# A change to a kernel

A Trainium2 kernel in raw Bass. Each change is traced through the code before it is run; then its result is given, and at the end why.

## The inputs

From the reference program:

~~~python
D_MODEL = 1024
BATCH = 1
SEQ = 512
DEPTH = 2
N_A_LAYERS = DEPTH // 2
N_B_LAYERS = DEPTH - N_A_LAYERS
HEAD_DIM = 64
MIX_WIDTH = D_MODEL
MEM_HEADS = 4
MEM_WIDTH = MEM_HEADS * HEAD_DIM
MAIN_WIDTH = MIX_WIDTH - MEM_WIDTH
CHUNK = 128
A_GROUPS = 6
A_GROUP_DIM = MAIN_WIDTH // A_GROUPS
FOX_HEADS = MAIN_WIDTH // HEAD_DIM
Q_BLOCK = 128
N_MEM = 256
D_FF = -(-8 * D_MODEL // (3 * 256)) * 256
RMS_EPS = 1e-6
LN_EPS = 1e-5
FORGET_BIAS = 4.0
DEPTH_2 = 1
GRID_W = 64
CTX_LEN = 256
RWKV_WIDTH = 512
RWKV_HEAD = 64
RWKV_HEADS = RWKV_WIDTH // RWKV_HEAD
DECAY_LORA = 32
AAA_LORA = 32
GATE_LORA = 96
DIFF_WIDTH = D_MODEL - RWKV_WIDTH
DIFF_HEAD = 64
DIFF_HEADS = DIFF_WIDTH // (2 * DIFF_HEAD)
D_FF_2 = 2816
CONV_W = 3
ROPE_THETA = 10000.0
NORM_EPS = 1e-6
LN_X_EPS = 64e-5
SUBLN_EPS = 1e-5
ATTN_SCALE = DIFF_HEAD ** -0.5
RWKV_COLS = 3 * RWKV_WIDTH + DECAY_LORA + AAA_LORA + GATE_LORA
DIFF_QK = DIFF_HEADS * 2 * DIFF_HEAD
DIFF_V = DIFF_HEADS * 2 * DIFF_HEAD
def setup_inputs(seed=0):
    out = dict(first_inputs(seed))
    for name, value in second_inputs(seed + 1).items():
        if name != "x":
            out[name + "_2"] = value
    return out
def setup_inputs(seed=0):
    import zlib
    import numpy as np
    out = dict(_drawn_inputs(seed))
    spreads = {}
    factors = {'ln_mem': 5.145,
     'ln_v_b': 5.96,
     'b_forget': 28.248,
     'b_mod_2': 3.492,
     'g_pre_mix_2': 6.924,
     'g_post_mix_2': 8.0,
     'g_pre_ffn_2': 5.818,
     'g_post_ffn_2': 8.0,
     'w2_fwd_2': 43.373,
     'a0_fwd_2': 8.0,
     'a2_fwd_2': 5.32,
     'w2_bwd_2': 41.506,
     'a0_bwd_2': 8.0,
     'a2_bwd_2': 5.351,
     'k_a_2': 2.724,
     'r_k_2': 3.559,
     'ln_x_w_2': 200.0,
     'ln_x_b_2': 200.0,
     'lam_q1_2': 8.0,
     'lam_k1_2': 8.0,
     'lam_q2_2': 39.027,
     'lam_k2_2': 8.0,
     'subln_w_2': 200.0,
     'ffn_conv_b_2': 8.0,
     'ln_shared': 5.384,
     'c_ctx_2': 2.803,
     'w0_fwd_2': 6.923,
     'w0_bwd_2': 6.378,
     'k_k_2': 44.321}
    for name, (base, spread) in spreads.items():
        noise = np.random.default_rng([zlib.crc32(name.encode()), seed]).standard_normal(out[name].shape)
        drawn = base * np.exp(spread * noise) if base else spread * noise
        out[name] = jnp.asarray(drawn.astype(out[name].dtype))
    for name, factor in factors.items():
        out[name] = (out[name] * factor).astype(out[name].dtype)
    return out
~~~

## The kernel

This version passes the check below. Parts that the changes do not touch are left out, as marked.

~~~python
from contextlib import ExitStack
import numpy as np
import concourse.bass as bass
from concourse import mybir
F32 = mybir.dt.float32
ALU = mybir.AluOpType
ACT = mybir.ActivationFunctionType
AX_X = mybir.AxisListType.X
P = 128
D = 1024
KD = D // P
S = 512
NM = 256
NC_CTX = 256
D_FF = 2816
KF = D_FF // P
MAIN = 768
# ... lines 18 to 31 left out
O_SML = O_MOD + 256
# ... lines 33 to 50 left out
        self.eng, self.sem, self.count, self.per, self.i, self.k = eng, sem, 0, 0, None, 0
    def link(self, ins):
        ins.then_inc(self.sem, 1)
        if self.i is None:
            self.count += 1
            self.eng.wait_ge(self.sem, self.count)
        else:
            self.k += 1
            self.eng.wait_ge(self.sem, self.i * self.per + (self.count + self.k))
# ... lines 60 to 92 left out
def view(M, off, *dims):
    n = int(np.prod(dims))
    v = M[:, off:off + n]
    if len(dims) == 1:
        return v
    names = "abcde"[:len(dims)]
    return v.rearrange("p (" + " ".join(names) + ") -> p " + " ".join(names),
                       **{c: d for c, d in zip(names[1:], dims[1:])})
# ... lines 101 to 108 left out
    M = k.M
# ... lines 110 to 113 left out
    M = k.M
# ... lines 115 to 129 left out
        mm = pe.transpose(bank[:, j * P:(j + 1) * P], b, k.ident)
# ... lines 131 to 133 left out
        M, a = k.M, k.a
# ... lines 135 to 177 left out
        self.before, k.outs = k.outs, k.outs + KD * len(outs)
# ... lines 179 to 221 left out
        mm = pe.matmul(out[r, :], k.means[:, 0:32], sq[:, t * P:(t + 1) * P], start=start, stop=stop)
# ... lines 223 to 225 left out
        mm = pe.matmul(out[:, t * P:(t + 1) * P], k.ident[:, 32 * t:32 * t + 1].broadcast_to([P, P]), root, start=True, stop=True)
# ... lines 227 to 263 left out
        mm = column_sums(k, pe, j.sums, j.sq[:, (n - 1) % 2, :], False, n == KD - 1)
# ... lines 265 to 267 left out
    act.activation(j.root, j.sums, ACT.Sqrt, bias=k.eps).then_inc(j.rooted, 1)
# ... lines 269 to 277 left out
    for what, c in UPDATE_ORDER:
# ... lines 279 to 313 left out
        self.before, k.outs = k.outs, k.outs + KD * len(outs)
# ... lines 315 to 330 left out
        mm = column_sums(k, pe, j.sums, j.sq[:, c % SQUARES, :], c == 0, c == KD - 1)
# ... lines 332 to 346 left out
class Phase:
# ... lines 348 to 351 left out
    def steps(self, engine):
        step = {"sync": self.sync, "tensor": self.tensor, "vector": self.vector, "scalar": self.scalar, "pool": self.pool}[engine]
# ... lines 354 to 356 left out
def block_feature(pe, bank, w, c0, m, rhs, kc, k0=0, start=True, stop=True):
    for q in range(kc):
        mm = pe.matmul(bank, w[:, q, c0:c0 + m], rhs(k0 + q), start=start and q == 0, stop=stop and q == kc - 1)
# ... lines 360 to 368 left out
    def block(self, k, pe, bank, w, rhs, settled=True):
# ... lines 370 to 377 left out
        mm = pe.matmul(bank, act_chunk(q), w[:, q, :], start=q == 0, stop=q == kc - 1)
    return mm
def build(nc, a, out, stop=None, consts=None):
    k = Kit()
    k.a = a
    with ExitStack() as ctx:
        k.M = ctx.enter_context(nc.sbuf_tensor("sbuf", [P, WORDS], F32))
        k.psum = ctx.enter_context(nc.psum_tensor("psum", [P, 8 * 512], F32))
        k.bank = [k.psum[:, 512 * i:512 * (i + 1)] for i in range(8)]
        names = []
        def sem(name):
            names.append(name)
            return ctx.enter_context(nc.semaphore(name))
        k.sem = sem
        M = k.M
        k.ident = M[:, O_CST:O_CST + P]
# ... lines 394 to 402 left out
        k.turned, k.turn_read, k.out_sent, k.half_done = sem("turned"), sem("turn_read"), sem("out_sent"), sem("half_done")
# ... lines 404 to 491 left out
A_QM = A_VM + 2 * NM
A_V = A_QM + 2 * S
A_K = A_V + 4 * MAIN
assert A_K + 6 * S <= A_SCR
A_Q = A_Y
A_NEGC = A_Y + 6 * S
A_WS = A_Y
A_BC = A_Y + 2 * 6 * P
A_PT = A_A
A_PR = A_TMP
A_SP = A_K + 6 * S
assert A_SP + 2 * S <= A_SCR
def norm_phase(k, name, pre, post, fills=None):
    first, second, last = (fills.steps("tensor") if fills else []) + [None] * (0 if fills else 3)
# ... lines 506 to 548 left out
def mem_projection(k, L):
    t0 = k.plan
# ... lines 551 to 556 left out
    def keys(k, pe):
# ... lines 558 to 581 left out
def input_projection_a(k, aside, lead):
    t0 = k.plan
    k.plan += 7
    M = k.M
    A, U, V, QM = view(M, A_A, KD, S), view(M, A_B, 6, S), view(M, A_V, 4, MAIN), view(M, A_QM, 2, S)
    T = view(M, A_K, 4, 4, N2)
    turned = [T[:, n] for n in range(4)]
# ... lines 589 to 591 left out
    first = k.seven_inputs
# ... lines 593 to 596 left out
    units = [Unit(2, [A], turned, first, feature(U, 4))]
# ... lines 598 to 681 left out
def spatial_prepare(k):
    M = k.M
    V, WS, BC = view(M, A_V, 4, MAIN), view(M, A_WS, 12, P), view(M, A_BC, 3, MAIN)
    turned, st = k.sem("ws_turned"), k.sem("v_stats")
# ... lines 686 to 717 left out
def spatial_gate(k):
    M = k.M
    V, WS, BC, U, MIX = (view(M, A_V, 4, MAIN), view(M, A_WS, 12, P), view(M, A_BC, 3, MAIN), view(M, A_B, 6, S),
# ... lines 721 to 731 left out
    def vector(k, dve):
        for g in range(6):
            dve.wait_ge(mixed, g + 1)
            bias = BC[:, 2:3, g * P:(g + 1) * P].broadcast_to([P, 4, P])
# ... lines 736 to 743 left out
def attention_output(k, L, w, post, between=None):
    M = k.M
# ... lines 746 to 748 left out
    scored, maxed, raised, _, turned, copied, halved, valued, inverted, spread, spread_read, taken = (
# ... lines 750 to 753 left out
    units = [(c, i) for c in range(pairs) for i in range(4)]
    N, NF = 4 * pairs, 4 * fox
    u0, c0, f0 = k.attention_count["copied"], k.attention_count["valued"], k.attention_count["halved"]
# ... lines 757 to 762 left out
    t0 = k.plan
# ... lines 764 to 767 left out
    Q, K, V = view(M, A_Q, 6, S), view(M, A_K, 6, S), view(M, A_V, 4, MAIN)
    QM, KM, VM = view(M, A_QM, 2, S), view(M, A_KM, 2, NM), view(M, A_VM, 2, NM)
    NEGC, MIX, Y = view(M, A_NEGC, S), view(M, A_MIX, KD, S), view(M, A_Y, KD, S)
    PT, PTM, PR, SP = view(M, A_PT, 2, 8, S), view(M, A_PT, 2, 4, S), view(M, A_PR, 4, S), view(M, A_SP, 2, S)
    top, total, scale = view(M, O_SML, 4), view(M, O_SML + 4, 4, 4), view(M, O_SML + 20, 4, 4)
    half = lambda h: slice(64 * h, 64 * h + 64)
    keys = lambda n: P * (units[n][1] + 1) if n < NF else NM
    bank_of = lambda b: k.bank[b if b < 6 else b - 6]
    def score(n, h):
        return (k.bank[2 * ((n + 1) % 2) + h] if n < NF else k.bank[4 + h])[:, :keys(n)]
# ... lines 778 to 791 left out
    def scores(pe, n):
        c, i = units[n]
        if n < NF:
            if n >= 2:
                pe.wait_ge(raised, by_head(n - 2, 1))
        elif n > NF:
            pe.wait_ge(raised, by_head(n - 1, 1))
        elif fox:
            pe.wait_ge(copied, by_unit(n - 1))
            pe.wait_ge(halved, f0 + n)
        for h in range(2):
            rows = half(h)
            q, key = (Q[rows, c, i * P:(i + 1) * P], K[rows, c, :keys(n)]) if n < NF else \
                (QM[rows, c - fox, i * P:(i + 1) * P], KM[rows, c - fox, :])
            mm = pe.matmul(score(n, h), q, key, start=True, stop=n >= NF)
            if n >= NF:
                mm.then_inc(scored, 1)
        if n >= NF:
            return
        if n == 0:
            pe.wait_ge(k.bf_in, 32)
        for h in range(2):
            rows = slice(64 * h, 64 * h + 12)
            head = 64 * h + 2 * c + h
            pe.matmul(score(n, h), k.ident[rows, head:head + 1].broadcast_to([12, P]), NEGC[rows, :keys(n)], start=False, stop=False)
        for h in range(2):
            pe.matmul(score(n, h)[:, i * P:], k.ident, k.causal, start=False, stop=True).then_inc(scored, 1)
    def turns(pe, n):
        c, i = units[n]
        if n >= NF:
            if n % 4 == 0 and c > fox:
                pe.wait_ge(spread_read, by_pair(c - 1))
            elif n > NF:
                pe.wait_ge(copied, by_unit(n - 1))
            elif fox:
                pe.wait_ge(taken, by_pair(c - 1))
        for h in range(2):
            pe.wait_ge(raised, by_head(n, h))
            if 1 <= n < NF:
                pe.wait_ge(*((halved, f0 + n) if h else (copied, by_unit(n - 1))))
            for j in range(keys(n) // P):
                mm = pe.transpose(turned_keys(n, h)[:, j * P:(j + 1) * P], raised_rows(n, h)[:, j * P:(j + 1) * P], k.ident)
            mm.then_inc(turned, 1)
    def values(pe, c):
# ... lines 836 to 847 left out
        mm.then_inc(valued, 1)
# ... lines 849 to 856 left out
    def tensor(k, pe):
# ... lines 858 to 868 left out
        early = iter([(b, q) for q in range(6) for b in range(4)])
# ... lines 870 to 907 left out
    def vector(k, dve):
        def maximum(n):
            for h in range(2):
                t = top[:, 2 * (n % 2) + h:2 * (n % 2) + h + 1]
                dve.wait_ge(scored, by_head(n, h))
                k.dve.link(dve.tensor_reduce(t, score(n, h), AX_X, ALU.max))
                dve.tensor_scalar(t, t, -factor, None, ALU.mult).then_inc(maxed, 1)
        def copy(n):
            c, i = units[n]
            dve.wait_ge(turned, by_head(n, 1))
            if c >= 2:
                dve.wait_ge(valued, by_pair(c - 2))
            dve.tensor_copy(PT[:, c % 2, 4:4 + i + 1, i * P:(i + 1) * P],
                            turned_keys(n, 1).rearrange("p (j q) -> p j q", q=P)).then_inc(halved, 1)
        def invert(c):
            dve.wait_ge(raised, by_head(4 * c + 3, 1))
# ... lines 924 to 926 left out
            dve.reciprocal(scale[:, rows, :], total[:, rows, :]).then_inc(inverted, 1)
        def take(c):
            dve.wait_ge(spread_read, by_pair(c))
            dve.wait_ge(valued, by_pair(c))
# ... lines 931 to 947 left out
        for b in range(KD):
            dve.wait_ge(k.half_done, 2 * t0 + b + 1)
# ... lines 950 to 952 left out
    def scalar(k, act):
        def power(n):
            c, i = units[n]
            for h in range(2):
                u = 2 * (n % 2) + h
                act.wait_ge(maxed, by_head(n, h))
                if n >= 2:
                    act.wait_ge(turned, by_head(n - 2, h))
                act.activation(raised_rows(n, h), score(n, h), ACT.Exp, bias=top[:, u:u + 1], scale=factor,
                               accum_out=total[:, 2 * (c % 2) + h, i:i + 1]).then_inc(raised, 1)
        def copy(n):
            c, i = units[n]
            act.wait_ge(turned, by_head(n, 0 if n < NF else 1))
            if c < fox:
                if c >= 2:
                    act.wait_ge(valued, by_pair(c - 2))
                dst, src = PT[:, c % 2, 0:i + 1, i * P:(i + 1) * P], turned_keys(n, 0)
            else:
                if fox:
                    act.wait_ge(valued, by_pair(fox - 2))
                dst, src = PTM[:, c - fox, :, i * P:(i + 1) * P], k.bank[6]
            act.activation(dst, src.rearrange("p (j q) -> p j q", q=P), ACT.Copy).then_inc(copied, 1)
        def read_spread(c):
# ... lines 976 to 978 left out
            act.activation(SP[:, c % 2, :], spread_bank(c), ACT.Copy).then_inc(spread_read, 1)
# ... lines 980 to 1002 left out
class Seven:
    def __init__(self, k, t0, units, scratch, copies, width=S // 2):
        self.t0, self.units, self.base = t0, units, k.sevens
        k.sevens += len(units)
        self.product, self.sum, self.copied, self.added, self.inputs = (k.seven[x] for x in SEVEN_SIGNALS)
        self.S, self.CP = view(k.M, scratch, 2, 2, 512), view(k.M, copies, 3, width)
# ... lines 1009 to 1018 left out
    def wait_product(self, eng, u, p):
        if p == 3:
            eng.wait_ge(self.half_done, 2 * (self.t0 + self.units[u].tile + 1))
# ... lines 1022 to 1057 left out
    def copy(self, act, u):
        self.wait_product(act, u, 1)
        if u >= 1:
            self.wait_added(act, u - 1, "u2")
        act.activation(self.CP[:, 0, :], self.bank(1), ACT.Copy).then_inc(self.copied, 1)
    def input_sums(self, dve, u):
        unit = self.units[u]
        T1, T2, T3, T4 = unit.turned
        def difference(out, plus, minus):
            edges = sorted({c for x in (plus, minus) for a, b, _ in x for c in (a, b)})
            part = lambda x, a, b: next(v[:, :, a - c0:b - c0] for c0, c1, v in x if c0 <= a and b <= c1)
# ... lines 1069 to 1077 left out
    def weight_sums(self, dve, u):
# ... lines 1079 to 1084 left out
        dve.tensor_tensor(self.sums(u, 2), self.sums(u, 1), A11, ALU.subtract).then_inc(self.sum, 1)
        dve.tensor_tensor(A21, A11, A21, ALU.subtract).then_inc(self.sum, 1)
    def last_sum(self, dve, u):
# ... lines 1088 to 1090 left out
        dve.tensor_tensor(A12, A12, self.sums(u, 2), ALU.subtract).then_inc(self.sum, 1)
# ... lines 1092 to 1105 left out
    def __init__(self, tile, x, turned, inputs, out, by_token=False):
        self.tile, self.inputs, self.out, self.by_token = tile, inputs, out, by_token
        self.parts, self.turned = token_quarters(x), turned
# ... lines 1109 to 1115 left out
def token_quarters(x):
    total = sum(y.shape[2] for y in x)
    def part(chunks, lo, hi):
        out, at_ = [], 0
        for y in x:
            n = y.shape[2]
            a, b = max(lo, at_), min(hi, at_ + n)
            if a < b:
                out.append((a - lo, b - lo, y[:, chunks, a - at_:b - at_]))
            at_ += n
        return out
    top, low = slice(0, 4), slice(4, 8)
    return part(top, 0, total // 2), part(top, total // 2, total), part(low, 0, total // 2), part(low, total // 2, total)
def input_projection_b(k, lead):
    t0 = k.plan
    k.plan += 11
    M = k.M
    A, B = view(M, A_A, KD, S), view(M, A_B, KD, S)
    Q, K, V, QM, NEGC = view(M, A_Q, 6, S), view(M, A_K, 6, S), view(M, A_V, 4, MAIN), view(M, A_QM, 2, S), view(M, A_NEGC, S)
# ... lines 1135 to 1138 left out
    Z, E, R = NEGC[0:12, :], view(M, A_SCR, S)[0:12, :], view(M, A_SCR + S, S)[0:12, :]
    first = k.seven_inputs
# ... lines 1141 to 1145 left out
    units = [Unit(2, [B], TB, first + 1, feature(K, 4))]
# ... lines 1147 to 1176 left out
    def scalar(k, act):
        for h in range(4):
            act.wait_ge(k.half_done, 2 * t0 + h + 1)
            act.activation(K[:, h, :], k.bank[h], ACT.Copy).then_inc(read, 1)
        for u in range(len(units)):
            seven.copy(act, u)
            if u == FORGET + 1:
                act.wait_ge(k.half_done, 2 * (t0 + 7))
                act.activation(Z, k.bank[7][0:12, :], ACT.Copy).then_inc(read, 1)
            if u == FORGET + 2:
                act.wait_ge(logged, 1)
                k.act.link(act.activation(E, E, ACT.Exp, scale=-1.0))
                act.activation(E, E, ACT.Ln, bias=1.0).then_inc(logged, 1)
# ... lines 1190 to 1246 left out
def ffn_up(k, name, nth, w1, w2, c1, c2, lead, conv=None, aside=None):
    t0 = k.plan
    k.plan += 2 * UNITS
    M, s, gate = k.M, k.up, 1 if conv else 0
# ... lines 1251 to 1265 left out
    copied = lambda u, t: 2 * (nth * UNITS + u) + t + 1
# ... lines 1267 to 1279 left out
    def wait_product(eng, u, p, t):
        if (p, t) == (3, 1):
            eng.wait_ge(k.half_done, 2 * (t0 + 2 * u + 2))
# ... lines 1283 to 1320 left out
    def copies(k, act, u):
        for t in range(2):
# ... lines 1323 to 1325 left out
            act.activation(CP[:, t, 0, :], bank_of(u, 1, t), ACT.Copy).then_inc(s["copied"], 1)
# ... lines 1327 to 1334 left out
    def conv_scalar(k, act):
        for u in range(UNITS):
# ... lines 1337 to 1339 left out
            for n, b in enumerate((1, 0)):
                for t in range(2):
                    act.wait_ge(s["added"], added(u, ("c21", "c12")[n], t))
                    act.activation(conv_out(u, t, b), CT[:, t, b, :], ACT.Identity, scale=vec(u, b, t, "tap1"),
                                   bias=vec(u, b, t, "bias")).then_inc(s["centred"], 1)
# ... lines 1345 to 1352 left out
    def vector(k, dve):
# ... lines 1354 to 1372 left out
        def last_sums(u):
            for t in range(2):
# ... lines 1375 to 1377 left out
                dve.tensor_tensor(A12, A12, sums(t, 2), ALU.subtract).then_inc(s["sum"], 1)
# ... lines 1379 to 1420 left out
        first = weight_sums(0)
# ... lines 1422 to 1452 left out
def ffn_down(k, name, nth, w, post, up, aside=None):
    t0 = k.plan
    k.plan += 16
    M, s, G = k.M, k.down, KD // 2
# ... lines 1457 to 1468 left out
    copied = lambda g: nth * G + g + 1
# ... lines 1470 to 1472 left out
    def wait_tile(eng, g, what):
# ... lines 1474 to 1480 left out
    def tensor(k, pe):
# ... lines 1482 to 1487 left out
        early = ((1, "11"), (2, "12"))
        for t, (p, what) in enumerate(early):
            pe.wait_ge(k.up["added"], 2 * (len(ADDS) * ((nth + 1) * UNITS - 1) + ADDS.index("c22")) + t + 1)
            wait_tile(pe, 0, what)
            piece(p, what, range(UNITS - 1))
        for p, what in early:
            piece(p, what, (UNITS - 1,)).then_inc(s["product"], 1)
# ... lines 1495 to 1521 left out
    def vector(k, dve):
        def weight_sums(g):
# ... lines 1524 to 1530 left out
            dve.tensor_tensor(SB[2], SB[1], A11, ALU.subtract).then_inc(s["sum"], 1)
            dve.tensor_tensor(A21, A11, A21, ALU.subtract).then_inc(s["sum"], 1)
# ... lines 1533 to 1535 left out
            dve.tensor_tensor(SB[4], A12, SB[2], ALU.subtract).then_inc(s["sum"], 1)
# ... lines 1537 to 1560 left out
    def scalar(k, act):
# ... lines 1562 to 1565 left out
        def copy(g):
            act.wait_ge(s["product"], product(g, 1))
            if g >= 1:
                act.wait_ge(s["added"], added(g - 1, "u2"))
            act.activation(CP[:, 0, :], bank_of(g, 1), ACT.Copy).then_inc(s["copied"], 1)
        def square(g, b):
            act.wait_ge(s["added"], added(g, ("c12", "c21")[b]))
            post_square_scalar(k, act, post, 2 * g + 1 - b, post.src[:, 2 * g + b, :])
# ... lines 1574 to 1582 left out
    M = k.M
# ... lines 1584 to 1637 left out
T_ALL = NC_CTX + S
TT = T_ALL // P
LAM_INIT = 0.8 - 0.6 * 1.0
LN_X_EPS = 64e-5
CH = 64
NPAIR = 8
DECAY = -float(np.exp(-0.5))
D_Q = A_Y
D_K = D_Q + 4 * S
D_V = D_K + 4 * T_ALL
D_ROPE = D_V + TT * 512
D_PT = D_ROPE + P + 2 * S
D_P = D_PT + 2 * TT * S
D_LAM = D_P + 6 * T_ALL
# ... lines 1652 to 1654 left out
R_R = A_Y
R_K = R_R + 4 * T_ALL
R_V = R_K + 4 * T_ALL
R_KK = R_V + 4 * T_ALL
R_WA = R_KK + 4 * T_ALL
R_GL = R_WA + T_ALL
R_YB = R_GL + S
R_TMP = R_YB + 4 * S
R_BONUS = R_TMP + 4 * T_ALL
assert R_BONUS + 4 * S <= WORDS
LEVELS = 5
NCH = T_ALL // CH
# ... lines 1667 to 1685 left out
RW_RING = [("RATE", 1024), ("B", 2048), ("LOFF", LEVELS * 512), ("K", 2048), ("VTK", 1024), ("S", 1024), ("T", 512), ("KTK", 512), ("BTK", 512), ("KV", 512), ("SA", 512)]
RW = regions([(R_TMP, WORDS), (A_A, A_B), (O_RING, O_VEC)],
             [("AR", 4096), ("X", 2048), ("GB", 2048), ("GK", 2048), ("SIG", 1024)] + RW_RING)
MOD_DERIVED = ("gx", "gc", "gf", "pm", "pf")
class Adaptive:
    def __init__(self, k):
        self.done = 0
        self.rows_out, self.turned = k.sem("mod_rows_out"), k.sem("mod_turned")
# ... lines 1694 to 1697 left out
    def fills(self, k, banks=(5, 2, 3, 4, 5)):
        g, t0, rows = self.done, k.plan, self.rows
# ... lines 1700 to 1702 left out
        turned = [k.bank[b][:, 256:260].rearrange("p (n two) -> p n two", two=2) for b in banks[1:]]
        own = [slice(32 * i, 32 * i + 2) for i in range(4)]
# ... lines 1705 to 1717 left out
        def turn(k, pe):
            pe.wait_ge(self.rows_out, g + 1)
            for n in range(2):
                for i in range(4):
                    mm = pe.transpose(turned[i][:, n, :], rows[own[i], n * P:(n + 1) * P], k.ident[own[i], own[i]])
# ... lines 1723 to 1729 left out
        def scalar(k, act):
            act.wait_ge(k.half_done, 2 * (t0 + 4))
            act.activation(rows[0:98, :], out[0:98, :], ACT.Copy).then_inc(self.rows_out, 1)
        def vector(k, dve):
            dve.wait_ge(self.turned, 4 * g + 4)
            b = O_VEC + VCOL["b_mod_2"] + 8 * g
            bias = k.M[:, b:b + 8].rearrange("p (c o) -> p c o", o=1)
            for i in range(4):
                two = slice(8 * g + 2 * i, 8 * g + 2 * i + 2)
                ins = dve.tensor_tensor(self.MOD[:, two, :], turned[i], bias[:, 2 * i:2 * i + 2, :].broadcast_to([P, 2, 2]), ALU.add)
# ... lines 1740 to 1760 left out
def diff_projection(k, lead):
    t0 = k.plan
    k.plan += 6
    M = k.M
    A, C = view(M, A_A, KD, S), k.ctxT
    Q, K, V = view(M, D_Q, 4, S), view(M, D_K, 4, T_ALL), view(M, D_V, TT, 512)
# ... lines 1767 to 1769 left out
    T = view(M, D_PT, 8, S)
    L = view(M, D_LAM, 4, HEAD)
    prod = view(M, D_P, 2, HEAD)
    lam = view(M, O_SML + 100, 4)
    rotated, dots, exps, roped = k.sem("rotated"), k.sem("lam_dots"), k.sem("lam_exps"), k.sem("roped")
    blocks = [Q[:, n, :] for n in range(4)] + [K[:, n, NC_CTX:] for n in range(4)]
    k.lam = lam[:, 3:4]
    HALF_ALL = T_ALL // 2
    turned = [view(M, o, 4, HALF_ALL) for o in (A_B, A_B + 4 * HALF_ALL, D_P + 2 * HEAD, D_P + 2 * HEAD + 4 * HALF_ALL)]
    k.seven_inputs += 1
    first = k.seven_inputs
    def feature(f0):
        return lambda b, n: K[:, f0 + b, n * HALF_ALL:(n + 1) * HALF_ALL]
    def token(c):
        return lambda b, n: V[:, 3 * n:3 * n + 3, c * 256 + b * P:c * 256 + b * P + P]
    units = [Unit(2 + c, [C, A], turned, first, feature(2 * c)) for c in range(2)]
    units += [Unit(4 + c, [C, A], turned, first, token(c), True) for c in range(2)]
    seven = Seven(k, t0, units, A_MIX + KD * 160, D_PT + 8 * S, HALF_ALL)
# ... lines 1788 to 1804 left out
        pe.matmul(k.bank[7], rot, blocks[n], start=True, stop=True).then_inc(rotated, 1)
# ... lines 1806 to 1821 left out
    def vector(k, dve):
# ... lines 1823 to 1831 left out
        for h in range(4):
            dve.wait_ge(k.half_done, 2 * t0 + h + 1)
            dve.tensor_scalar(Q[:, h, :], q_bank(h), HEAD ** -0.5, None, ALU.mult).then_inc(read, 1)
        for u in range(len(units)):
            seven.last_sum(dve, u)
            for n, c in enumerate(("c11", "u2", "v2")):
                seven.add(dve, u, c)
                if n + 1 in turned_at[u]:
                    rope(turned_at[u][n + 1])
            if u + 1 < len(units):
                seven.weight_sums(dve, u + 1)
            for n, c in enumerate(("u3", "c22", "c21", "c12")):
                seven.add(dve, u, c)
                if n == 1 and 4 in turned_at[u]:
                    rope(turned_at[u][4])
            if u == 0:
                for n in range(2):
                    k.dve.link(dve.tensor_tensor(prod[:, n, :], L[:, 2 * n, :], L[:, 2 * n + 1, :], ALU.mult))
                dve.tensor_reduce(lam[:, 0:2], prod, AX_X, ALU.add).then_inc(dots, 1)
        dve.wait_ge(exps, 1)
        k.dve.link(dve.tensor_tensor(lam[:, 2:3], lam[:, 0:1], lam[:, 1:2], ALU.subtract))
        dve.tensor_scalar(lam[:, 3:4], lam[:, 2:3], LAM_INIT, None, ALU.add)
    def scalar(k, act):
        for u in range(len(units)):
            seven.copy(act, u)
            if u == 1:
                act.wait_ge(dots, 1)
                act.activation(lam[:, 0:2], lam[:, 0:2], ACT.Exp).then_inc(exps, 1)
    return Phase("diff_projection", sync=sync, tensor=tensor, vector=vector, scalar=scalar)
def diff_attention(k):
# ... lines 1862 to 1896 stand in the diff
            mm = pe.matmul(k.bank[VALUE], V[:, j, h * P:(h + 1) * P], PT[:, h % 2, j, :], start=j == 0, stop=j == TT - 1)
        if TT - 1 in keys:
# ... lines 1899 to 1943 stand in the diff
    def take(dve, h):
# ... lines 1945 to 1970 stand in the diff
        act.wait_ge(taken, h0 + h + 1)
        act.activation(SQ[:, h, :], MIX[:, 4 + h, :], ACT.Square).then_inc(squared, 1)
    ph = Phase("diff_attention", tensor=tensor, vector=vector, scalar=scalar)
    ph.soft = True
    return ph
def diff_sum(k, pe, h):
    SQ, floor = view(k.M, D_SQ, 4, S), view(k.M, O_SML + 40, 4, 4)
    squared, summed, _, _ = k.diffpost
    out = k.bank[7][:, h * P:(h + 1) * P]
    pe.wait_ge(squared, h + 1)
    column_sums(k, pe, out, SQ[:, h, :], True, False)
    for t in range(4):
        mm = pe.matmul(out[32 * t:32 * t + 32, :], floor[:, h, t:t + 1].broadcast_to([P, 32]), k.ident, start=False, stop=True)
    mm.then_inc(summed, 1)
def latents(k, pe, what):
    W, A, C = view(k.M, A_MIX, KD, 160), view(k.M, A_A, KD, S), k.ctxT
    raised, m0 = k.attention["raised"], k.attention_count["raised"]
    if what == "gate":
        pe.wait_ge(raised, m0 + 32)
        block_feature(pe, k.bank[2][0:96, :], W, 64, 96, lambda q: A[:, q, :], KD).then_inc(k.latents, 1)
        return
    if what == "context":
        pe.wait_ge(raised, m0 + 31)
    bank, rhs, chunks = {"context": (k.bank[1][:, :NC_CTX], C, range(KD)), "first": (k.bank[0], A, range(0, KD // 2)),
                         "last": (k.bank[0], A, range(KD // 2, KD))}[what]
    for q in chunks:
        for r, c0 in ((0, 0), (64, 32)):
            mm = pe.matmul(bank[r:r + 32, :], W[:, q, c0:c0 + 32], rhs[:, q, :], start=q == 0, stop=q == KD - 1)
    if what == "last":
        mm.then_inc(k.latents, 1)
def diff_spread(k, pe):
    inverted, spread, n0 = k.diffpost[3], k.attention["spread"], k.attention_count["spread"]
    ROOT = view(k.M, D_ROOT, 4, P)
    pe.wait_ge(inverted, 1)
    for h in range(4):
        spread_columns(k, pe, k.bank[4 + h], ROOT[:, h, :]).then_inc(spread, 1)
def diff_post(k, mods):
    M = k.M
    O, ROOT = view(M, A_MIX, KD, S)[:, 4:8, :], view(M, D_ROOT, 4, P)
    _, summed, rooted, inverted = k.diffpost
    spread, n0 = k.attention["spread"], k.attention_count["spread"]
    g = M[:, O_SML + 110:O_SML + 111]
    products, _, turn = mods.tensor
    def scalar(k, act):
        mods.scalar(k, act)
        act.wait_ge(summed, 4)
        act.activation(ROOT.rearrange("p a b -> p (a b)"), k.bank[7], ACT.Sqrt, scale=D / P).then_inc(rooted, 1)
    def tensor(k, pe):
        products(k, pe)
        diff_sum(k, pe, 3)
        turn(k, pe)
        latents(k, pe, "gate")
# ... lines 2023 to 2035 left out
def load_masks(k, sp):
# ... lines 2037 to 2041 left out
    everything = slice(0, P)
    for h in range(2):
        rows = slice(h * CH, (h + 1) * CH)
# ... lines 2045 to 2052 left out
        other = slice((1 - h) * CH, (2 - h) * CH)
# ... lines 2054 to 2061 left out
def rwkv_projection(k):
    t0 = k.plan
    k.plan += 6
    M = k.M
    A, C = view(M, A_A, KD, S), k.ctxT
    R, K, V = (view(M, o, 4, T_ALL) for o in (R_R, R_K, R_V))
    WA, GL, W2A = view(M, R_WA, T_ALL), view(M, R_GL, S), view(M, R_W2A, 2, 512)
    w = k.a["w_in_2"][0].rearrange("(c p) n -> p c n", p=P)
    free, centred = k.sem("rwkv_bank_free"), k.sem("rwkv_centred")
    KK = view(M, R_KK, 4, T_ALL)
    SQ, N = view(M, R_TMP, 2, T_ALL), view(M, R_TMP + 2 * T_ALL, 2, T_ALL)
# ... lines 2073 to 2077 left out
    gains, gained, weighed, bonus_sum, bonus_copied = (
        k.sem(f"bonus_{x}") for x in ("latents", "gains", "weighed", "summed", "copied"))
    weighed_gain = k.sem("bonus_gain_weighed")
    items = [("lat", 0), ("gl", 0)] + [(x, f) for x in "krv" for f in range(4)]
    first = {"k": 2, "r": 6, "v": 10}
    pair = lambda n: n % 3
    of = lambda n, x: n - first[x] if first[x] <= n < first[x] + 4 else None
    column = {"r": 0, "k": 4, "v": 8}
    def part(n):
        x, f = items[n]
        if x == "gl":
            return GL[0:96, :], [col(k, "rwkv_g_taps", t)[0:96, :] for t in range(3)], 96, 64
        dst = {"r": R, "k": K, "v": V}[x][:, f, :]
        return dst, [col(k, f"rwkv_tap{t}", column[x] + f) for t in range(3)], P, (f % 2) * P
    def latent_parts():
        return [(slice(r, r + 32), WA[r:r + 32, :], [col(k, "rwkv_wl_taps", t)[r:r + 32, :] for t in range(3)], c0)
# ... lines 2094 to 2117 left out
    def tensor(k, pe):
        steps = begin(k, "tensor", pe)
        for n, (x, f) in enumerate(items):
# ... lines 2121 to 2128 left out
            two = [k.bank[2 * pair(n)], k.bank[2 * pair(n) + 1]]
            _, _, m, c0 = part(n)
# ... lines 2131 to 2133 left out
            if x in "kv":
                block_feature(pe, two[1][0:m, :NC_CTX], wt, c0, m, lambda q: C[:, q, :], KD)
# ... lines 2136 to 2140 left out
            block_feature(pe, two[0][0:m, :], wt, c0, m, lambda q: A[:, q, :], KD).then_inc(k.half_done, 1)
# ... lines 2142 to 2168 left out
    def scalar(k, act):
        steps = begin(k, "scalar", act)
        for n, (x, f) in enumerate(items):
# ... lines 2172 to 2184 left out
            if n < 2:
                act.wait_ge(k.latents, n + 1)
            else:
                act.wait_ge(k.half_done, 2 * t0 + n - 1)
            if x == "lat":
                for rows, dst, taps, _ in latent_parts():
                    for o, d0, cnt in segments(n):
                        ins = act.activation(dst[:, d0:d0 + cnt], k.psum[rows, o:o + cnt], ACT.Copy, scale=taps[1])
            else:
                dst, taps, m, _ = part(n)
                for o, d0, cnt in segments(n):
                    ins = act.activation(dst[:, d0:d0 + cnt], k.psum[0:m, o:o + cnt], ACT.Copy, scale=taps[1])
# ... lines 2197 to 2207 left out
            if x == "r":
# ... lines 2209 to 2211 left out
                act.activation(N[:, f % 2, :], k.psum[:, 512 * 6:512 * 6 + T_ALL], ACT.Sqrt).then_inc(rooted, 1)
            if x == "v" and f < 2:
                for g in (2 * f, 2 * f + 1):
                    act.wait_ge(bonus_sum, g + 1)
                    act.activation(BONUS[:, g, :], k.bank[6 + g % 2], ACT.Copy).then_inc(bonus_copied, 1)
        act.activation(k.M[0:1, O_SML + 205:O_SML + 206], k.eps[0:1, :], ACT.Sigmoid)
    def vector(k, dve):
# ... lines 2219 to 2229 left out
        for n, (x, f) in enumerate(items):
# ... lines 2231 to 2234 left out
            if x == "lat":
                for rows, dst, taps, _ in latent_parts():
                    for o, d0, cnt in segments(n):
                        ins = neighbours(k.psum[rows, o:o + cnt], dst[:, d0:d0 + cnt], taps, cnt)
# ... lines 2239 to 2243 left out
            if x == "k":
                dve.wait_ge(free, n + 1)
                dve.tensor_scalar(KK[:, f, :], K[:, f, :], col(k, "k_k_2", f), None, ALU.mult).then_inc(scaled, 1)
# ... lines 2247 to 2250 left out
                dve.tensor_tensor(BT[:, f, :], g[:, 0, :], K[:, f, NC_CTX:], ALU.mult).then_inc(weighed_gain, 1)
# ... lines 2252 to 2267 left out
HEADS = (slice(0, CH), slice(CH, 2 * CH))
def by_head(pe, out, lhsT, rhs, start=True, stop=True):
    for h in HEADS:
        mm = pe.matmul(out[h], lhsT[h], rhs[h], start=start, stop=stop)
# ... lines 2272 to 2274 left out
        mm = pe.matmul(out[o], lhsT[h], rhs[h], start=start, stop=stop)
    return mm
def rwkv_loop(k):
    M = k.M
# ... lines 2279 to 2283 left out
    K = [[v(RW["K"] + 512 * (2 * n + d), 4, 2, CH) for d in range(2)] for n in range(2)]
    GB, GK = ([v(RW[x] + 1024 * n, 8, 2, CH) for n in range(2)] for x in ("GB", "GK"))
    XY = [v(RW["X"] + 1024 * n, 2, 8, CH) for n in range(2)]
    Y, X = [x[:, 0] for x in XY], [x[:, 1] for x in XY]
# ... lines 2288 to 2293 left out
    ident = [k.ident[h, h] for h in HEADS]
# ... lines 2295 to 2299 left out
    both = lambda name, w: mask(k, name, 0, 2 * w).rearrange("p (d w) -> p d w", d=2).unsqueeze(2).broadcast_to([P, 2, 4, w])
# ... lines 2301 to 2324 left out
    def tensor_steps(k, pe):
        wait = lambda name, value: pe.wait_ge(sems[name], value)
        def latents(b, d):
            tok = block_tokens(b, d)
            pe.matmul(k.bank[home(b, d)], WA[0:33, tok], W2A[0:33, d, :], start=True, stop=True)
            for f in range(4):
                mm = pe.matmul(k.bank[home(b, d) + 1][:, f * P:(f + 1) * P], W2A[64:97, d, f * P:(f + 1) * P], WA[64:97, tok],
                               start=True, stop=True)
            mm.then_inc(sems["latent_done"], 1)
# ... lines 2334 to 2383 left out
                mm.then_inc(sems["turned"], 1)
# ... lines 2385 to 2455 left out
        nothing = iter(())
# ... lines 2457 to 2503 left out
    def scalar_steps(k, act):
        wait = lambda name, value: act.wait_ge(sems[name], value)
# ... lines 2506 to 2509 left out
        def exps(b, d):
# ... lines 2511 to 2519 left out
            act.activation(GAM[b % 2][d].unsqueeze(3), incl[:, :, :, CH - 1:CH], ACT.Exp, scale=DECAY).then_inc(sems["exps"], 1)
        def tokens_copied(value, dst, bank, scale=1.0):
            wait("turned", value)
            act.activation(flat(dst), k.bank[bank], ACT.Copy, scale=scale).then_inc(sems["tok_copied"], 1)
# ... lines 2524 to 2530 left out
        for n in range(-1, NCH + 1):
            m, live = n - 1, 0 <= n < NCH
            for lv in range(LEVELS):
                if live:
                    for d in range(2):
                        wait("t_done", halves(n, lv, d))
                        act.activation(flat(T[:, half(d), :]), k.bank[d][:, 0:256], ACT.Copy).then_inc(sems["t_copied"], 1)
                if lv == 0:
                    if m >= 0:
                        wait("kv_done", m + 1)
                        act.activation(flat(KV), k.bank[4], ACT.Copy).then_inc(sems["kv_copied"], 1)
# ... lines 2542 to 2544 left out
                if lv == 1:
                    if m >= 0:
                        wait("sa_done", m + 1)
                        act.activation(flat(SA), k.bank[4], ACT.Copy).then_inc(sems["sa_copied"], 1)
# ... lines 2549 to 2561 left out
    def vector_steps(k, dve):
        wait = lambda name, value: dve.wait_ge(sems[name], value)
# ... lines 2564 to 2584 left out
                dve.scalar_tensor_tensor(out=Kf, in0=Kf, scalar=1.0, in1=src["K"][:, :, block_tokens(b, d)], op0=ALU.add,
                                         op1=ALU.mult).then_inc(sems["k_made"], 1)
# ... lines 2587 to 2611 left out
        def update(n, lv, d):
            wait("xy_done", halves(n, lv, d))
            y = flat(Y[n % 2][:, half(d), :])
            dve.tensor_tensor(y, y, k.bank[d][:, 256:512], ALU.subtract).then_inc(sems["xy"], 1)
# ... lines 2616 to 2669 left out
        wait = lambda name, value: pool.wait_ge(sems[name], value)
# ... lines 2671 to 2697 left out
def mixer_output(k, w, post):
    M = k.M
    t0 = k.plan
    k.plan += 4
    MIX, OUT = view(M, A_MIX, KD, S), view(M, A_Y, KD, S)
    V, BONUS, GL = view(M, R_V, 4, T_ALL), view(M, R_YB, 4, S), view(M, R_GL, S)
    AB, G, SQ = view(M, A_A, 4, S), view(M, A_A + 4 * S, 4, S), view(M, R_KK, 2, S)
# ... lines 2705 to 2709 left out
    made, gates, gated, centred, copied, inverted, spread, scaled, mixed = (
        k.sem(f"mixer_{x}") for x in ("made", "gates", "gated", "centred", "copied", "inverted", "spread", "scaled", "mixed"))
# ... lines 2712 to 2717 left out
    late, early = list(range(4)), list(range(4, KD))
# ... lines 2719 to 2724 left out
    def tensor(k, pe):
# ... lines 2726 to 2753 left out
        def part(b, chunks):
            if b % 2 == 0 and len(tiles) <= b // 2:
                tiles.append(k.pe_stream.take(KD, 256))
            for q in chunks:
                if b == 0 and q < 4:
                    pe.wait_ge(mixed, q + 1)
                mm = pe.matmul(block_bank(b), tiles[b // 2][:, q, (b % 2) * P:(b % 2 + 1) * P], MIX[:, q, :],
                               start=q == order(b)[0], stop=q == order(b)[-1])
            return mm
# ... lines 2763 to 2782 left out
        for b in range(KD):
            if b >= 4:
                pe.wait_ge(read, r0 + b - 3)
            part(b, late if b < 4 else order(b)).then_inc(k.half_done, 1)
        post_sum_tensor(k, pe, post)
    def scalar(k, act):
        load_root_table(k, act)
        for f in range(3):
            act.wait_ge(gates, f + 1)
            act.activation(G[:, f, :], gate_bank(f), ACT.Copy).then_inc(gated, 1)
        def square(f):
            act.wait_ge(centred, f + 1)
            if f >= 2:
                act.wait_ge(summed, n0 + f - 1)
            act.activation(SQ[:, f % 2, :], y_bank(f), ACT.Square).then_inc(squared, 1)
        def root(f):
            act.wait_ge(summed, n0 + f + 1)
            act.activation(ROOT[:, f, :], sum_bank(f)[:, f * P:(f + 1) * P], ACT.Sqrt, bias=eps, scale=1.0 / HEAD).then_inc(rooted, 1)
            act.activation(MIX[:, f, :], y_bank(f), ACT.Copy, scale=col(k, "ln_x_w_2", f)).then_inc(copied, 1)
# ... lines 2802 to 2806 left out
        act.activation(G[:, 3, :], gate_bank(3), ACT.Copy).then_inc(gated, 1)
# ... lines 2808 to 2811 left out
    def vector(k, dve):
# ... lines 2813 to 2833 left out
        for b in range(KD):
            dve.wait_ge(k.half_done, 2 * t0 + b + 1)
# ... lines 2836 to 2840 left out
    M = k.M
# ... lines 2842 to 2866 left out
def final_phase(k, out, post):
    X = view(k.M, A_A, 4, D)
    turned, copied, last_copied = k.turned, k.turn_read, k.sem("final_last_copied")
    n0 = 2 * KD + 1
    o = out[0].rearrange("(t p) d -> p t d", p=P)
    bank = lambda c: k.bank[2 + c % 5]
# ... lines 2873 to 2885 left out
    def scalar(k, act):
        root_scalar(k, act, post)
        for c in range(LAST):
            act.wait_ge(turned, n0 + c + 1)
            act.activation(block(c), turned_block(c), ACT.Copy).then_inc(copied, 1)
# ... lines 2891 to 2912 left out
def shape_constants():
    p = np.arange(P)
    ident = np.eye(P, dtype=np.float32)
# ... lines 2916 to 2932 left out
    earlier = [b[None, :] < a[:, None], b[None, :] > a[:, None]]
# ... lines 2934 to 2964 left out
~~~

## The check

Each version is built for the chip and then run in the instruction-level simulator with its race detector on. The run must end, and the outputs must be finite and agree with the reference within bounds. A version can fail by a data race, a semaphore race, a deadlock, NaN or inf, wrong values, a read of memory that it has not written, or a refusal by the build. The simulator fills memory that was never written with NaN and refuses most reads of bytes that still belong to an earlier tile. The race detector takes semaphore waits and drains, with what follows from them, as order. Queue order serves between TensorE's matmuls and transposes, except in the row-tile case below; on another engine it does not order a compute instruction's write after an earlier compute instruction's read, whatever the distance. It also counts as data races, when nothing orders them, two engines on one PSUM bank and 32-partition quadrant, reads included; two matmuls from different row tiles of one tiling mode into one bank and quadrant; and two Pool instructions in which different Q7 cores both read or both write the same 16 partitions, the cores being counted from each operand's start partition. A wait on an engine's compute instruction covers its earlier compute instructions. Most reads of SBUF or PSUM bytes last written under another tensor's name are refused, padding included.

## Change 1, to the kernel above

~~~diff
--- before.py
+++ after.py
@@ -1862,35 +1862,41 @@
     M = k.M
     Q, K, V = view(M, D_Q, 4, S), view(M, D_K, 4, T_ALL), view(M, D_V, TT, 512)
     MIX, SQ = view(M, A_MIX, KD, S), view(M, D_SQ, 4, S)
-    PT, PR = view(M, D_PT, 2, TT, S), view(M, D_P, 3, 2, T_ALL)
+    PT, PR = view(M, D_PT, 2, TT, S), view(M, D_P, 6, T_ALL)
+    raised_map = lambda u, m: PR[:, u % 4 if m == 0 else 4 + u % 2, :]
     top, total, ratio, floor = view(M, O_SML, 2, 2), view(M, O_SML + 4, 4, 2, 4), view(M, O_SML + 36, 2), view(M, O_SML + 40, 4, 4)
     units = [(h, i) for h in range(4) for i in range(4)]
     N = len(units)
     scored, maxed, raised, ready, turned, copied, valued, taken = (
         k.attention[x] for x in ("scored", "maxed", "raised", "ready", "turned", "copied", "valued", "taken"))
     m0, t0, u0, h0 = (k.attention_count[x] for x in ("scored", "turned", "copied", "valued"))
-    score = lambda m: k.psum[:, 1024 * m:1024 * m + T_ALL]
-    TURN, VALUE = 4, 6
+    region = lambda u, m: 2 * ((2 * u + m) % 3)
+    score = lambda u, m: k.psum[:, 512 * region(u, m):512 * region(u, m) + T_ALL]
+    TURN, VALUE = 7, 6
+    early, late = range(0, 4), range(4, TT)
+    of_turn = lambda u, part: 2 * u + (1 if part is early else 2)
     k.latents = k.sem("latents")
     k.diffpost = squared, summed, rooted, inverted = [k.sem(f"diffpost_{x}") for x in ("squared", "summed", "rooted", "inverted")]
-    def scores(pe, u, m):
+    def scores(pe, u):
         h, i = units[u]
         if u >= 1:
-            pe.wait_ge(raised, m0 + 2 * u - 1 + m)
-        r = slice(64 * m, 64 * m + 64)
-        pe.matmul(k.bank[2 * m], Q[r, h, i * P:(i + 1) * P], K[r, h, 0:512], start=True, stop=True)
-        pe.matmul(k.bank[2 * m + 1][:, :256], Q[r, h, i * P:(i + 1) * P], K[r, h, 512:768], start=True,
-                  stop=True).then_inc(scored, 1)
-    def turns(pe, u):
+            pe.wait_ge(raised, m0 + 2 * u - 1)
+        for keys in (slice(0, 512), slice(512, 768)):
+            for m in range(2):
+                r = slice(64 * m, 64 * m + 64)
+                mm = pe.matmul(score(u, m)[:, keys], Q[r, h, i * P:(i + 1) * P], K[r, h, keys], start=True, stop=True)
+                if keys.stop == T_ALL:
+                    mm.then_inc(scored, 1)
+    def turns(pe, u, part):
         pe.wait_ge(ready, u + 1)
-        if u >= 1:
-            pe.wait_ge(copied, u0 + u)
-        for j in range(TT):
-            mm = pe.transpose(k.bank[TURN + j // 4][:, (j % 4) * P:(j % 4 + 1) * P], PR[:, u % 3, 0, j * P:(j + 1) * P], k.ident)
+        if of_turn(u, part) >= 2:
+            pe.wait_ge(copied, u0 + of_turn(u, part) - 1)
+        for j in part:
+            mm = pe.transpose(k.bank[TURN][:, (j - part[0]) * P:(j - part[0] + 1) * P], raised_map(u, 0)[:, j * P:(j + 1) * P], k.ident)
         mm.then_inc(turned, 1)
     def values(pe, h, keys):
         if 0 in keys:
-            pe.wait_ge(copied, u0 + 4 * h + 4)
+            pe.wait_ge(copied, u0 + of_turn(4 * h + 3, late))
             if h >= 1:
                 pe.wait_ge(taken, h0 + h)
         for j in keys:
@@ -1899,45 +1905,43 @@
             mm.then_inc(valued, 1)
     def tensor(k, pe):
         for u in range(N + 2):
+            h, step = (u - 3) // 4 - 1, (u - 3) % 4
             if u < N:
-                scores(pe, u, 0)
-            h, step = (u - 2) // 4 - 1, (u - 2) % 4
-            if u < N:
-                scores(pe, u, 1)
+                scores(pe, u)
+            if u >= 3:
+                turns(pe, u - 3, late)
+            if u == N:
+                latents(k, pe, "context")
             if h >= 0 and step < 3:
                 values(pe, h, (2 * step, 2 * step + 1))
-            if u == N:
-                latents(k, pe, "context")
             if u >= 2:
-                turns(pe, u - 2)
-            if u % 4 == 3 and u >= 11:
-                diff_sum(k, pe, u // 4 - 2)
+                turns(pe, u - 2, early)
             if u == N:
                 latents(k, pe, "first")
         latents(k, pe, "last")
-        diff_sum(k, pe, 2)
+        turns(pe, N - 1, late)
         values(pe, 3, range(TT))
+        for h in range(3):
+            diff_sum(k, pe, h)
     def vector(k, dve):
         for u in range(N + 1):
             if u < N:
                 for m in range(2):
                     t = top[:, u % 2, m:m + 1]
                     dve.wait_ge(scored, m0 + 2 * u + m + 1)
-                    k.dve.link(dve.tensor_reduce(t, score(m), AX_X, ALU.max))
-                    dve.tensor_scalar(t, t, -1.0, None, ALU.mult).then_inc(maxed, 1)
+                    dve.tensor_reduce(t, score(u, m), AX_X, ALU.max, negate=True).then_inc(maxed, 1)
             if u >= 1:
                 v = u - 1
                 h, i = units[v]
-                r, pr = ratio[:, v % 2:v % 2 + 1], PR[:, v % 3]
+                r, one, two = ratio[:, v % 2:v % 2 + 1], raised_map(v, 0), raised_map(v, 1)
                 dve.wait_ge(raised, m0 + 2 * v + 2)
                 k.dve.link(dve.reciprocal(r, total[:, h, 1, i:i + 1]))
                 k.dve.link(dve.scalar_tensor_tensor(out=r, in0=total[:, h, 0, i:i + 1], scalar=k.lam, in1=r, op0=ALU.mult, op1=ALU.mult))
-                dve.scalar_tensor_tensor(out=pr[:, 0, :], in0=pr[:, 1, :], scalar=r, in1=pr[:, 0, :],
-                                         op0=ALU.mult, op1=ALU.subtract).then_inc(ready, 1)
+                dve.scalar_tensor_tensor(out=one, in0=two, scalar=r, in1=one, op0=ALU.mult, op1=ALU.subtract).then_inc(ready, 1)
                 if i == 3:
                     k.dve.link(dve.tensor_scalar(floor[:, h, :], total[:, h, 0, :], SUBLN_EPS * P / D, None, ALU.mult))
                     k.dve.link(dve.tensor_tensor(floor[:, h, :], floor[:, h, :], total[:, h, 0, :], ALU.mult))
-                if u % 4 == 1 and u >= 9:
+                if u % 4 == 2 and u >= 10:
                     take(dve, u // 4 - 2)
         take(dve, 2)
         take(dve, 3)
@@ -1945,26 +1949,34 @@
         dve.wait_ge(valued, h0 + h + 1)
         dve.tensor_copy(MIX[:, 4 + h, :], k.bank[VALUE]).then_inc(taken, 1)
     def scalar(k, act):
+        def raise_map(u, m):
+            h, i = units[u]
+            act.wait_ge(maxed, m0 + 2 * u + m + 1)
+            if m == 0 and u >= 4:
+                act.wait_ge(turned, t0 + of_turn(u - 4, late))
+            elif m == 1 and u >= 2:
+                act.wait_ge(ready, u - 1)
+            act.activation(raised_map(u, m), score(u, m), ACT.Exp, bias=top[:, u % 2, m:m + 1],
+                           accum_out=total[:, h, m, i:i + 1]).then_inc(raised, 1)
+        def copy(v, part):
+            h, i = units[v]
+            act.wait_ge(turned, t0 + of_turn(v, part))
+            if h >= 2:
+                act.wait_ge(valued, h0 + h - 1)
+            act.activation(PT[:, h % 2, part[0]:part[-1] + 1, i * P:(i + 1) * P],
+                           k.bank[TURN][:, 0:len(part) * P].rearrange("p (j q) -> p j q", q=P), ACT.Copy).then_inc(copied, 1)
         for u in range(N + 2):
             if u < N:
-                if u >= 3:
-                    act.wait_ge(turned, t0 + u - 2)
-                h, i = units[u]
-                for m in range(2):
-                    act.wait_ge(maxed, m0 + 2 * u + m + 1)
-                    act.activation(PR[:, u % 3, m, :], score(m), ACT.Exp, bias=top[:, u % 2, m:m + 1],
-                                   accum_out=total[:, h, m, i:i + 1]).then_inc(raised, 1)
+                raise_map(u, 0)
+            if u >= 3:
+                copy(u - 3, late)
+            if u < N:
+                raise_map(u, 1)
             if u >= 2:
-                v = u - 2
-                h, i = units[v]
-                act.wait_ge(turned, t0 + v + 1)
-                if h >= 2:
-                    act.wait_ge(valued, h0 + h - 1)
-                act.activation(PT[:, h % 2, :, i * P:(i + 1) * P],
-                               k.psum[:, 512 * TURN:512 * TURN + T_ALL].rearrange("p (j q) -> p j q", q=P),
-                               ACT.Copy).then_inc(copied, 1)
-                if u % 4 == 2 and u >= 10:
-                    square(act, u // 4 - 2)
+                copy(u - 2, early)
+            if u % 4 == 3 and u >= 11:
+                square(act, u // 4 - 2)
+        copy(N - 1, late)
         square(act, 2)
         square(act, 3)
     def square(act, h):
~~~

### Trace

**1. Hunks in order.**
- Names: `PR` becomes six rows of T_ALL=768 at D_P. Map 0 takes rows u%4, map 1 takes rows 4+u%2. Scores rotate over bank pairs 0-1, 2-3, 4-5. `TURN` moves from 4 to 7, and VALUE stays 6.
- `scores`: both maps sit in one call, interleaved by keys, with one wait on `raised`.
- `turns`: split into early (4 blocks) and late (2 blocks). `turned` and `copied` now count 32 each.
- `tensor`: new order, with `diff_sum` 0 to 2 moved to the end.
- `vector`: a reduce with `negate=True` replaces link plus multiply, and `take` moves to u=10 and u=14.
- `scalar`: `raise_map` and `copy` are new, and `square` moves to u=11 and u=15.

**2. Score regions.** Let n=2u+m, with pair n%3. u=0 gives n=0 in banks 0-1 and n=1 in 2-3. u=1 gives n=2 in 4-5 and n=3 in 0-1. u=8 gives n=16 in 2-3 and n=17 in 4-5. u=15 gives n=30 in 0-1 and n=31 in 2-3. `score(u, m)[:, keys]` gives 512 words in the first bank and 256 in the second, so no matmul crosses a bank.

Can n overwrite n-3 too soon? `pe.wait_ge(raised, m0 + 2 * u - 1)` means maps 0..2u-2 have been raised. n=2u needs 2u-3, and n=2u+1 needs 2u-2, so both are covered. The reduce of each map precedes its exp through `maxed`. While PE writes 2u and 2u+1, ACT or DVE may still read 2u-1, which is the third pair.

**3. Row tiles.** Map 0 uses rows 0-63 and map 1 rows 64-127. Within a unit the two maps have different pairs. A pair changes row tile at every reuse, but n-3 reaches n through `scored`, `maxed`, `raised` and the PE wait. Could `scored` be met by the wrong row tile? Map 0's increment is issued first, and the Trainium skill's tensor-engine page says matmuls complete in program order even when tiled. That closes it, and the wait covers the 0:512 piece too.

**4. Banks 4-5 and 7 against the preceding phase.** Banks 4-5 are first written at u=1, after `raised` m0+1. That exp follows `maxed`, which follows DVE's projection adds, and it follows ACT's copies, so every earlier reader is covered. Bank 7 is first written by `turns(0, early)` after `ready` 1, which is later still. Unit 0 uses banks 0-3 with no wait in both versions.

**5. Turn numbering.** PE issues early 0 at u=2; late 0 and early 1 at u=3; late 1 and early 2 at u=4. `of_turn` gives 1; 2, 3; 4, 5. At u=17 come late 14 (30) and early 15 (31), and after the loop late 15 (32). ACT copies in the same order. Each turn after the first waits `copied` >= of_turn-1, so bank 7 has been read before it is rewritten. Early fills 512 words and late 256. The destination slices are 0:4 and 4:6 of TT=6, and the shapes match. `part is early` receives the same range object everywhere.

**6. PR reuse.** Map 0 of u overwrites row u%4, last used by u-4. `turned` >= t0+of_turn(u-4, late) covers both transposes and, through `ready`, DVE's in-place write. Map 1 overwrites the row of u-2, whose only reader is DVE's subtraction; `ready` >= u-1 is exactly that unit's count. Row 4 starts at D_P+3072 and overlaps the projection's `turned` data up to D_P+3200. Does unit 0 write it too early? `maxed` follows `scored`, which covers all earlier PE reads and DVE writes, so no.

**7. DVE.** `top[:, u % 2, m:m+1]` is rewritten for u after `scored` for u, behind `raised` 2u-1, so ACT's reads from u-2 are done. Dropping the link is harmless because DVE no longer reads t. A negated maximum is the same value as multiplying by -1. Whether the builder takes `negate` is not printed; nothing shown speaks against it. `r` is still linked before use, and its reuse two units later follows the next unit's links. `two` and `one` both start at partition 0 in SBUF, so the quadrant hang does not arise.

**8. Values and takes.** h=0 runs at PE u=7,8,9, h=1 at 11,12,13 and h=2 at 15,16,17. `copied` 8 for h=0 comes from ACT u=6. `take(0)` at DVE u=10 needs `valued` 1 from PE u=9; PE u=11 then waits `taken` 1. `take(1)` at 14 serves PE u=15. Head 3 waits `copied` 32 and `taken` 3 after the loop, and `take(2)` needs `valued` 3 from u=17. `copy` for v=8 starts at ACT u=10 with `valued` 1 from u=9, so PT[0] is free.

**9. Can the loops deadlock?** ACT u first needs `scored` for u and late u-4 (PE u-1). It then copies late u-3, which PE issues after scores(u), needing only `raised` 2u-1 and the early copy of ACT u-1. `raise_map(u, 1)` needs `ready` u-1 from DVE loop u-1. The early copy of u-2 needs PE's turn behind the late copy, already issued. `square(0)` at u=11 needs DVE u=10, which needs only `raised` 20. The tail runs turns(15, late) after `copied` 31, then copy 32, values 3, take 3, square 3. No cycle appears.

**10. Latents.** "context" writes bank 1 and "first" bank 0 after `raised` m0+31, that is n=30, which really lies in banks 0-1. "gate" writes bank 2 after m0+32, n=31, in banks 2-3. Nothing else writes bank 0 between "first" and "last". ACT reaches raise_map(15,0) without needing PE u=16, since its turn requirement is 24, issued at PE u=14.

**11. Bank 7 shared with `diff_sum`.** `diff_sum(0)` waits only `squared` 1, which is met at ACT u=11, long before `copy(N - 1, late)` reads bank 7. Does it overwrite that turn? `values(pe, 3, range(TT))` stands before it and waits `copied` u0+32, so the last read is over. Floors are written before the matching `take`, hence before `squared`. Groups in one quadrant of bank 7 run one after another, so the cleared accumulate bits hurt no open group. `diff_post` still adds h=3 and waits `summed` 4. Its fills and bank 4-7 spread follow the same `copied` wait.

**12. Counts outside.** `turned` and `copied` grow from 16 to 32. Any later user would be in left-out lines; the printed later code uses `raised` (still 32) and `spread`. The place of D_SQ is left out, but the two moved squares only come later.

**13. Forecast.** The riskiest new access is `diff_sum` writing bank 7 after the transposes; the `copied` wait in `values` for head 3 closes it. The rotating score pairs are closed by `raised` 2u-1. What remains open is the unseen acceptance of `negate` and the left-out count users. A pass is expected.

Verdict before the run: it passes the check (chance of passing: 88 in 100).

### Result

The version passed the check. It also gave the right result on a Trainium2 chip.

## Why change 1 passed

A near version failed with a data race:

~~~text
PsumBankConflict: PSUM bank conflict (core 0): DVE READ(psum) and the earlier PE WRITE(psum) both use PSUM bank 1, partitions 0-31, and nothing orders them: the earlier instruction is PE instruction #3937 and engine DVE is only synchronized with PE instructions through #3936.
Prior Instruction I-5802 :  PE Matmult wait:S[diff_narrowed]>=1 out=[dt.float32@psum_set+768:[[4096, 128], [1, 256]]] in=[dt.float32@sbuf_set+3430656:[[53100, 64], [1, 256]], dt.float32@sbuf_set+3428608:[[53100, 64], [1, 128]]] start_tensor_calc=True stop_tensor_calc=True tile_size=(64, 128) tile_position=(64, 0)  update:S[attention_scored]++1
[cut]
~~~

From that version to this one (the hunks that bear on the fault; 5 others are left out):

~~~diff
--- before.py
+++ after.py
@@ -1870,8 +1871,9 @@
         k.attention[x] for x in ("scored", "maxed", "raised", "ready", "turned", "copied", "valued", "taken"))
     m0, t0, u0, h0 = (k.attention_count[x] for x in ("scored", "turned", "copied", "valued"))
-    region = lambda u, m: (2 * u + m) % 3
-    score = lambda u, m: k.psum[:, T_ALL * region(u, m):T_ALL * region(u, m) + T_ALL]
-    TURN, VALUE = 3 * T_ALL, 6
-    narrowed = k.sem("diff_narrowed")
+    region = lambda u, m: 2 * ((2 * u + m) % 3)
+    score = lambda u, m: k.psum[:, 512 * region(u, m):512 * region(u, m) + T_ALL]
+    TURN, VALUE = 7, 6
+    early, late = range(0, 4), range(4, TT)
+    of_turn = lambda u, part: 2 * u + (1 if part is early else 2)
     k.latents = k.sem("latents")
     k.diffpost = squared, summed, rooted, inverted = [k.sem(f"diffpost_{x}") for x in ("squared", "summed", "rooted", "inverted")]
@@ -1880,26 +1882,20 @@
         if u >= 1:
             pe.wait_ge(raised, m0 + 2 * u - 1)
-            pe.wait_ge(scored, m0 + 2 * u)
-        wide = lambda m: slice(256, 768) if region(u, m) == 1 else slice(0, 512)
-        narrow = lambda m: slice(0, 256) if region(u, m) == 1 else slice(512, 768)
-        for m, part in ((0, narrow), (1, wide), (0, wide), (1, narrow)):
-            r, keys = slice(64 * m, 64 * m + 64), part(m)
-            if (m, part) == (1, narrow):
-                pe.wait_ge(narrowed, u + 1)
-            mm = pe.matmul(score(u, m)[:, keys], Q[r, h, i * P:(i + 1) * P], K[r, h, keys], start=True, stop=True)
-            if (m, part) in ((0, wide), (1, narrow)):
-                mm.then_inc(scored, 1)
-            elif part is narrow:
-                mm.then_inc(narrowed, 1)
-    def turns(pe, u):
+        for keys in (slice(0, 512), slice(512, 768)):
+            for m in range(2):
+                r = slice(64 * m, 64 * m + 64)
+                mm = pe.matmul(score(u, m)[:, keys], Q[r, h, i * P:(i + 1) * P], K[r, h, keys], start=True, stop=True)
+                if keys.stop == T_ALL:
+                    mm.then_inc(scored, 1)
+    def turns(pe, u, part):
         pe.wait_ge(ready, u + 1)
-        if u >= 1:
-            pe.wait_ge(copied, u0 + u)
-        for j in range(TT):
-            mm = pe.transpose(k.psum[:, TURN + j * P:TURN + (j + 1) * P], PR[:, u % 3, 0, j * P:(j + 1) * P], k.ident)
+        if of_turn(u, part) >= 2:
+            pe.wait_ge(copied, u0 + of_turn(u, part) - 1)
+        for j in part:
+            mm = pe.transpose(k.bank[TURN][:, (j - part[0]) * P:(j - part[0] + 1) * P], raised_map(u, 0)[:, j * P:(j + 1) * P], k.ident)
         mm.then_inc(turned, 1)
     def values(pe, h, keys):
         if 0 in keys:
-            pe.wait_ge(copied, u0 + 4 * h + 4)
+            pe.wait_ge(copied, u0 + of_turn(4 * h + 3, late))
             if h >= 1:
                 pe.wait_ge(taken, h0 + h)
~~~

The score banks are the delicate place. DVE reduces map 0 while PE may still be writing map 1 of the same unit, and the checker counts two engines on one bank and quadrant as a race even at disjoint columns. The line that keeps it right is `region = lambda u, m: 2 * ((2 * u + m) % 3)`. Every 768-word map then owns a whole bank pair, and `raised` at `m0 + 2 * u - 1` frees the pairs being rewritten.

The near version packed maps 768 words apart, so bank 1 held the end of region 0 (words 512-767) and the start of region 1 (768-1023). In unit 0 the `(0, wide)` matmul raised `scored` to `m0 + 1`, and `(1, narrow)` followed into bank 1. The message shows that last matmul: `psum_set+768`, 256 columns, `tile_position=(64, 0)`, wait on `diff_narrowed`. DVE was synchronized only through #3936, the one before #3937. The DVE instruction is not printed. It is likely the `tensor_reduce` of `score(0, 0)`, whose 768 words reach into bank 1. `narrowed` ordered the two row tiles on PE but not DVE's read.

The rule comes from the check's text and message, and the PSUM page states the same hazard. The simulator and chip runs both passed this version.

The trace in hindsight. The forecast was right. Step 2 decided it: three whole bank pairs, with map 2u-1 in the third pair while PE writes 2u and 2u+1. Step 3 covers the row tiles.

Step 9 is false at "which needs only raised 20": DVE u=10 also waits `scored` up to 22 and, in `take`, `valued` 1. PE u=10 and PE u=9 supply these without `square(0)`, so there is still no cycle. Its "needing only `raised` 2u-1 and the early copy of ACT u-1" also leaves out `ready` u-2, which the late turn waits for; the early turn at PE u-1 has already waited for that count, so this adds no cycle either.

The passing result settles that the build accepts `negate=True`, and that no left-out user breaks on the counts of 32. Step 12 left the place of D_SQ open, and step 6 used a HEAD of 64 whose definition is not printed. The pass settles both for this check.

To carry over. When PSUM score regions are repacked or rotated, list the banks that each region touches, and check that no bank being read by one engine also holds columns that TensorE may still be writing for a neighbouring region.
